# Layer stack mixing RWKV, attention, retention, MoBA, feed-forward and expert blocks

A Trainium2 kernel in Tile, and a series of changes to it. Each change is traced through the code, then its result is given.

The kernel runs a sequence of layers on 256 tokens; weights are streamed by `Stream`, split into high and low F32R halves except for the expert blocks of kind "m", and consumed in plan order by `ws.take()`. In `Mixer`, Python generators for the RWKV part, the dilated attention and the column projections are interleaved by `weave`, which fixes at build time the order in which their instructions are emitted. `solve` inverts small triangular blocks on the vector engine, passes them through the DRAM tile `xd` into `wt`, and finishes them with matmuls; `chain` then uses `wt`. PSUM is shared out as pools of one-bank tiles, among them `ps`, `rw`, `at` and `yt`. Dependencies between engines and DMA queues come from the tracked reads and writes of each tile, and from slots that are freed when their tile is finished with.

## The inputs

The reference program's inputs, by name, type and shape:

~~~text
x: float32 [1, 256, 1024]
ffn1_norm: float32 [1, 1024]
ffn1_w_gate: float32 [1, 1024, 2816]
ffn1_w_up: float32 [1, 1024, 2816]
ffn1_w_down: float32 [1, 2816, 1024]
mix_norm: float32 [1, 1024]
w_in: float32 [1, 1024, 7712]
gate_bias: float32 [1, 2048]
attn_w_up: float32 [1, 256, 1024]
rwkv_mu: float32 [1, 3360]
rwkv_w0: float32 [1, 1024]
rwkv_w2: float32 [1, 64, 1024]
rwkv_a0: float32 [1, 1024]
rwkv_a2: float32 [1, 64, 1024]
rwkv_g2: float32 [1, 160, 1024]
rwkv_k_k: float32 [1, 1024]
rwkv_k_a: float32 [1, 1024]
rwkv_r_k: float32 [1, 16, 64]
rwkv_ln_w: float32 [1, 1024]
rwkv_ln_b: float32 [1, 1024]
rwkv_w_out: float32 [1, 1024, 1024]
w_o: float32 [1, 1024, 1024]
ffn2_norm: float32 [1, 1024]
ffn2_w_gate: float32 [1, 1024, 2816]
ffn2_w_up: float32 [1, 1024, 2816]
ffn2_w_down: float32 [1, 2816, 1024]
final_norm: float32 [1024]
ret_norm_2: float32 [1, 1024]
ret_w_in_2: float32 [1, 1024, 6144]
ret_w_out_2: float32 [1, 2048, 1024]
kv_norm_2: float32 [1024]
w_kv_2: float32 [1024, 2048]
attn_norm_2: float32 [1, 1024]
w_q_2: float32 [1, 1024, 1024]
w_o_2: float32 [1, 1024, 1024]
ffn_norm_2: float32 [2, 1024]
router_group_w_2: float32 [2, 1024, 4]
router_group_b_2: float32 [2, 4]
router_expert_w_2: float32 [2, 4, 1024, 4]
router_expert_b_2: float32 [2, 4, 4]
expert_w_gate_2: float32 [2, 4, 4, 1024, 512]
expert_w_up_2: float32 [2, 4, 4, 1024, 512]
expert_w_down_2: float32 [2, 4, 4, 512, 1024]
final_norm_2: float32 [1024]
~~~

## The kernel

This version passes the check below. Parts that the changes do not touch are left out, as marked.

~~~python
from collections import deque
from contextlib import ExitStack
import concourse.bass as bass
import concourse.tile as tile
from concourse import mybir
from concourse.masks import make_identity
F32 = mybir.dt.float32
F32R = mybir.dt.float32r
AF = mybir.ActivationFunctionType
ALU = mybir.AluOpType
AX = mybir.AxisListType.X
PSUM = bass.MemoryType.PSUM
P = 128
S = 256
D = 1024
KD = D // P
F = 2816
EPS = 1e-6
def brow(ap, n=P):
    return bass.AP(ap.tensor, ap.offset, [[0, n]] + [list(d) for d in ap.ap])
def weave(*gens, extra=None):
    last = len(gens)
    gens = list(gens) + [extra] * (extra is not None)
    clock, ready, cond = 0.0, [0.0] * len(gens), [None] * len(gens)
    alive = set(range(len(gens)))
    while alive - {last}:
        free = []
        for i in sorted(alive):
            if cond[i] is not None and cond[i]():
                cond[i], ready[i] = None, clock
            if cond[i] is None:
                free.append(i)
        now = [i for i in free if ready[i] <= clock]
        if not now:
            clock = min(ready[i] for i in free)
            continue
        i = now[0]
        try:
            r = next(gens[i])
        except StopIteration:
            alive.discard(i)
            continue
        if callable(r):
            cond[i] = r
        else:
            clock += r[0]
            ready[i] = clock + r[1]
def run(gen):
    weave(gen)
class Unit:
    def __init__(self, hi, lo):
        self.h, self.l = hi, lo
    def hi(self, k, c0, c1):
        return self.h[:, k, c0:c1]
    def lo(self, k, c0, c1):
        return self.l[:, k, c0:c1]
class Stream:
# ... lines 58 to 66 left out
    def slots(self, es, name, n, **kw):
        pool = es.enter_context(
            self.net.tc.tile_pool(name=name, bufs=n, reuse_waits="tile", **kw)
        )
        tok = (pool, name)
        self.tokens.extend([tok] * n)
        return tok
    def drop(self, tok):
        self.tokens = deque(t for t in self.tokens if t is not tok)
    def halves(self, es, name, n, **kw):
        self.hp = es.enter_context(
            self.net.tc.tile_pool(name=name, bufs=n, reuse_waits="tile", **kw)
        )
        self.ahead = n
    def block(self, t, i):
        k, cols = self.blocks[i][1].shape[1:]
        return t[:, :k * cols].rearrange("p (k c) -> p k c", k=k)
    def pump(self, upto=None):
        while self.loaded < len(self.blocks) and self.tokens:
            tok = next(
                (t for t in self.tokens if t[0] not in self.temp or self.loaded < self.temp[t[0]]), None
            )
            if tok is None:
                break
            self.tokens.remove(tok)
            t = tok[0].tile([P, 2048], F32, tag=tok[1], name=tok[1])
# ... lines 93 to 96 left out
    def splits(self, upto):
        while self.split < min(upto, len(self.parts)):
            i, j, last = self.parts[self.split]
            kind, src = self.blocks[i]
            if kind == "m" or i >= self.loaded:
# ... lines 102 to 112 left out
            for x in "hl":
                u.append(
                    self.hp.tile([P, 1024], F32R, tag=x + "w", name=x + "w")[:, :k * cols].rearrange(
# ... lines 116 to 119 left out
            self.done[self.split] = Unit(*u)
            if last:
                self.tokens.append(self.raw.pop(i)[1])
            self.split += 1
    def ready(self):
        self.pump()
        self.splits(self.taken + self.ahead)
        self.pump()
# ... lines 128 to 144 left out
class Net:
    def __init__(self, ctx, tc, a):
        self.tc, self.nc, self.a, self.ctx = tc, tc.nc, a, ctx
        nc = self.nc
        self.const = ctx.enter_context(tc.tile_pool(name="const", bufs=1))
        self.small = ctx.enter_context(tc.tile_pool(name="small", bufs=4))
        self.res = ctx.enter_context(tc.tile_pool(name="res", bufs=1))
        self.xp = None
        self.ident = self.const.tile([P, P], F32, name="ident")
        make_identity(nc, self.ident)
        self.mhalf = self.const.tile([P, 8], F32, name="mhalf")
        nc.gpsimd.memset(self.mhalf, -0.5)
    def pool(self, es, name, bufs=1, **kw):
        return es.enter_context(
            self.tc.tile_pool(name=name, bufs=bufs, reuse_waits="tile", **kw)
        )
    def banks(self, es, **kw):
        for name, n in kw.items():
            pool = self.pool(es, "b" + name, n, space=PSUM)
            setattr(
                self, name,
                lambda pool=pool, name=name: pool.tile([P, 512], F32, tag=name, name=name),
            )
    def moe_consts(self, pool):
        nc, a = self.nc, self.a
        mk = lambda shape, name: pool.tile(shape, F32, name=name)
# ... lines 171 to 189 left out
    def open_x(self):
        self.xp = self.tc.tile_pool(name="xp", bufs=1, side="right", reuse_waits="tile")
        return self.xp.__enter__().tile([P, 2, D], F32, name="x")
    def close_x(self):
        self.xp.__exit__(None, None, None)
    def gains(self, es, **kw):
        self.gp = self.pool(es, "gain", 2, **kw)
    def load_gain(self, ap):
        g = self.gp.tile([P, D], F32, tag="gain", name="gain")
        self.nc.gpsimd.dma_start(g, brow(ap))
        return g
    def halve(self, hi, lo, src):
        self.nc.scalar.activation(hi, src, AF.Copy)
        self.nc.vector.tensor_tensor(lo, src, hi, op=ALU.subtract)
    def mm3(self, out, ah, al, bh, bl, start, stop):
        mm = self.nc.tensor.matmul
        mm(out, ah, bh, start=start, stop=False)
        mm(out, ah, bl, start=False, stop=False)
        mm(out, al, bh, start=False, stop=stop)
    def wst(self, out, u, nk, c0, xh, xl, k0=0, start=True, stop=True):
        for k in range(nk):
            self.mm3(
                out, u.hi(k, c0, c0 + P), u.lo(k, c0, c0 + P), xh[:, k0 + k, :], xl[:, k0 + k, :],
                start and k == 0, stop and k == nk - 1,
            )
            if k % 4 == 3 or k == nk - 1:
                yield 0.33 * (k % 4 + 1), 0.0
# ... lines 217 to 224 left out
    def normed(self, scr, x, b, *outs):
        nc = self.nc
        rs = self.small.tile([P, 1], F32, tag="rs", name="rs")
# ... lines 228 to 234 left out
    def wide(self, ps, us, xh, xl):
        for b in range(2):
            for i, u in enumerate(us):
                yield from self.wmv(
                    ps[:, b * 256:(b + 1) * 256], u, 4, 0, 256, xh, xl, b, k0=4 * i,
                    start=i == 0, stop=i == 1,
                )
    def squares(self, scr, x, b):
        nc = self.nc
        s = [self.small.tile([P, 1], F32, tag=f"ss{h}", name=f"ss{h}") for h in range(2)]
# ... lines 245 to 263 left out
    def halves_of_x(self):
        return [
            self.res.tile([P, KD, S], F32R, tag=f"x{i}", name=f"x{i}") for i in "hl"
        ]
    def add(self, x, accs, b, scale=1.0):
        for h in range(2):
            xs = x[:, b, h * 512:(h + 1) * 512]
            self.nc.vector.scalar_tensor_tensor(
                xs, accs[2 * b + h], scale, xs, op0=ALU.mult, op1=ALU.add
            )
    def down(self, accs, u, nk, xh, xl, k0, first, last):
        for b in range(2):
            for h in range(2):
                yield from self.wmv(
                    accs[2 * b + h], u, nk, h * 512, h * 512 + 512, xh, xl, b, k0=k0,
                    start=first, stop=last,
                )
    def rope(self, pool, ps, cos, sin, out, perm):
        nc = self.nc
        r = pool.tile([P, 512], F32, tag="rr", name="rr")
# ... lines 284 to 290 left out
    def softmax(self, pool, sc, scale):
        nc = self.nc
        mx = self.small.tile([P, 1], F32, tag="mx", name="mx")
        nc.vector.tensor_reduce(mx, sc, axis=AX, op=ALU.max)
        nc.vector.tensor_scalar(mx, mx, -scale, None, op0=ALU.mult)
        sm = self.small.tile([P, 1], F32, tag="sm", name="sm")
        nc.scalar.activation(sc, sc, AF.Exp, bias=mx, scale=scale, accum_out=sm)
        rl = self.small.tile([P, 1], F32, tag="rl", name="rl")
        nc.vector.reciprocal(rl, sm)
        return rl
def kcols(w, c0, c1):
    return w[:, c0:c1].rearrange("(k p) c -> p k c", p=P)
def krows(w, r0, r1, c0=0, c1=D):
    return w[r0:r1, c0:c1].rearrange("(k p) c -> p k c", p=P)
# ... lines 305 to 312 left out
class Ffn:
    def __init__(self, net, ws, xh, xl):
# ... lines 315 to 320 left out
        def up():
            hh = pool.tile([P, 2, S], F32R, tag="hh", name="hh")
            hl = pool.tile([P, 2, S], F32R, tag="hl", name="hl")
# ... lines 324 to 329 left out
            sg = pool.tile([P, 512], F32, tag="sg", name="sg")
# ... lines 331 to 334 left out
        def down(f0, h):
            for k in range(2):
                yield from net.down(
                    accs, ws.take(), 1, *h, k, f0 == 0 and k == 0, f0 + 256 == F and k == 1
                )
        prev = None
        for f0 in range(0, F, 256):
            run(up())
            if prev is not None:
                run(down(*prev))
            prev = f0, self.h
        run(down(*prev))
def mix_units(a):
    w = a["w_in"][0]
    two = lambda c: ("c", kcols(w, c, c + 2 * P))
    out = [two(5376), ("c", kcols(w, 5632, 5632 + P))]
    for q in range(4):
        out += [two(2304 + i * D + 2 * q * P) for i in (1, 0, 2)]
    out += [("k", kcols(w, c, c + 256)) for c in range(1536, 2304, 256)]
    gates = [two(5664 + i * P) for i in range(0, 16, 2)]
    out[-3:-3] = gates[:2]
    for p in range(2):
        for g in range(3):
            c = (2 * g + p) * P
            out += [("c", kcols(w, c, c + P)), ("c", kcols(w, 768 + c, 768 + c + P))]
        out += gates[3 * p + 2:3 * p + 5]
    out += [("r", krows(a["attn_w_up"][0], 0, 256))]
    out += [two_of(a["rwkv_w_out"][0], c) for c in range(0, D, 256)]
    out += [("r", krows(a["w_o"][0], k, k + 256)) for k in range(0, D, 256)]
    return out
def two_of(w, c):
    return "c", kcols(w, c, c + 2 * P)
class Mixer:
    def __init__(self, net, ws, xh, xl, xd, gd):
# ... lines 369 to 373 left out
        self.y = kp.tile([P, KD, S], F32, name="y")
        self.da = kp.tile([P, 2, S], F32, name="dat")
        rw = ExitStack()
        self.z, self.ra, self.mt, self.bkn, self.qk = {}, {}, {}, {}, {}
        with ExitStack() as zs:
            net.banks(zs, ps=2, rw=6)
            self.zp = net.pool(zs, "zp", 2, side="right")
            self.params()
            self.pool = net.pool(rw, "rwkv")
            self.dram = net.pool(rw, "rdram", space=bass.MemoryType.DRAM)
            self.gts = net.pool(zs, "gt0", 1, side="right")
            with ExitStack() as ps:
                self.pre = net.pool(ps, "prep", 2)
                self.setup()
                weave(
                    self.then(self.prep(0), self.prep(2)), self.then(self.prep(1), self.prep(3)),
                    self.then(
                        self.lora(), *(self.streams(q) for q in range(4)), self.gate_cols(0, 4)
                    ),
                )
        wt = self.wt = net.pool(rw, "wt").tile([P, 32, 96], F32, name="wt")
        self.gts = net.pool(rw, "gt", 2)
        net.banks(rw, ps=2, rw=4)
        with ExitStack() as ps:
            pool = net.pool(ps, "attn")
            net.banks(ps, at=2)
            self.attn_setup(pool)
            rest = self.then(self.wait(lambda: 1 in self.qk), self.gate_cols(10, 16))
            weave(
                self.solve(), self.attn_core(pool, 0), self.attn_core(pool, 1),
                self.then(
                    self.attn_v(), self.attn_cols(pool, 0), self.gate_cols(4, 10),
                    self.attn_cols(pool, 1),
                ),
                extra=rest,
            )
            self.attn_end()
        with ExitStack() as ps:
            self.cp = net.pool(ps, "chain", 2)
            net.banks(ps, yt=2)
            weave(self.chain(0), self.chain(1), rest)
        rw.close()
        net.banks(es, ps=4, acc=4)
        gp = net.pool(es, "gates")
        gates = gp.tile([P, 16, S], F32, name="gates")
        for i in range(0, 16, 4):
            nc.scalar.dma_start(gates[:, i:i + 4], self.gd[:, i:i + 4])
        net.gains(net.ctx, side="right")
        x = self.x = net.open_x()
        nc.scalar.dma_start(x, xd)
        yh, yl = (gp.tile([P, KD, S], F32R, name=f"y{i}") for i in "hl")
        dah, dal = (gp.tile([P, 2, S], F32R, name=f"da{i}") for i in "hl")
        net.halve(dah, dal, self.da)
        run(self.merge(gates, dah, dal, yh, yl))
        self.accs, self.bank = [net.acc() for _ in range(4)], net.ps
        for k in range(KD):
            run(net.down(self.accs, ws.take(), 1, self.xh, self.xl, k, k == 0, k == KD - 1))
        self.es = es
    def then(self, *gens):
        for g in gens:
            yield from g
    def wait(self, cond):
        yield cond
    def merge(self, gates, dah, dal, yh, yl):
        net, nc, ws = self.n, self.n.nc, self.ws
        v = lambda t: t.rearrange("p (c t) -> p c t", c=2)
        for c in range(0, KD, 2):
            net.halve(yh[:, c:c + 2], yl[:, c:c + 2], self.y[:, c:c + 2])
        for c in range(0, 16, 4):
            nc.scalar.activation(gates[:, c:c + 4], gates[:, c:c + 4], AF.Sigmoid)
        us = ws.take(2)
        for c in range(0, KD, 2):
            ps = net.ps()
            for j in range(2):
                for k, u in enumerate(us):
                    yield from net.wst(
                        ps[:, j * S:(j + 1) * S], u, 1, (c + j) * P, dah, dal, k0=k, start=k == 0, stop=k == 1
                    )
            gt = gates[:, c:c + 2, :]
            nc.vector.tensor_tensor(gt, gt, v(ps), op=ALU.mult)
        for c in range(0, KD, 2):
            ps = net.ps()
            for j in range(2):
                yield from net.wst(ps[:, j * S:(j + 1) * S], ws.take(), KD, 0, yh, yl)
            m, g1 = gates[:, KD + c:KD + c + 2, :], gates[:, c:c + 2, :]
            nc.vector.tensor_tensor(m, m, v(ps), op=ALU.mult)
            nc.vector.tensor_tensor(g1, g1, m, op=ALU.add)
            net.halve(self.xh[:, c:c + 2, :], self.xl[:, c:c + 2, :], g1)
    def params(self):
        nc, net, a = self.n.nc, self.n, self.n.a
        self.pz = [self.zp.tile([P, 2, S + 1], F32, name=f"pz{i}", bufs=1) for i in range(2)]
        for t in self.pz:
            nc.gpsimd.memset(t[:, :, 0:1], 0.0)
        self.npz = 0
        nat = self.zp.tile([P, P], F32, name="pnat", bufs=1)
        nc.gpsimd.memset(nat, 0.0)
        self.pcol, r = {}, 0
        items = [
            ("rwkv_mu", 26), ("rwkv_k_k", 8), ("rwkv_k_a", 8), ("rwkv_a0", 8), ("rwkv_r_k", 8),
            ("rwkv_ln_w", 8), ("rwkv_ln_b", 8), ("gate_bias", 16),
        ]
        for name, n in items:
            v = a[name][0]
            if len(v.shape) == 2:
                v = v.rearrange("h d -> (h d)")
            self.pcol[name] = r
            nc.gpsimd.dma_start(nat[r:r + n, :], v[0:n * P].rearrange("(j p) -> j p", p=P))
            r += n
        v = a["rwkv_mu"][0]
        nc.gpsimd.dma_start(nat[r:r + 1, 0:32], v[3328:3360].rearrange("(o p) -> o p", o=1))
        self.pcol["mu_tail"] = r
        ps = net.rw()
        nc.tensor.transpose(ps[:, 0:P], nat, net.ident)
        self.pt = self.keep.tile([P, P], F32, name="pt")
        nc.vector.tensor_copy(self.pt, ps[:, 0:P])
        self.omka = self.keep.tile([P, 8], F32, name="omka")
        nc.vector.tensor_scalar(
            self.omka, self.pt[:, self.pcol["rwkv_k_a"]:self.pcol["rwkv_k_a"] + 8], -1.0, 1.0,
            op0=ALU.mult, op1=ALU.add,
        )
    def par(self, name, j, n=P):
        c = self.pcol[name] + j
        return self.pt[:n, c:c + 1]
    def shift(self, ps, m, mus, outs):
# ... lines 498 to 502 left out
        d = self.zp.tile([P, 2, S], F32, tag="shd", name="shd", bufs=1)
# ... lines 504 to 509 left out
    def lora(self):
        net, nc, ws, kp = self.n, self.n.nc, self.ws, self.keep
        self.zz = self.zp.tile([P, S], F32, name="zz", bufs=1)
        self.sg = kp.tile([P, S], F32, name="sg")
        self.sg2 = kp.tile([32, S], F32, name="sg2")
        self.tw = self.zp.tile([65, S], F32, name="tw", bufs=1)
        nc.gpsimd.memset(self.tw[64:65, :], 1.0)
        ps = net.ps()
        for j in range(2):
            yield from net.wst(ps[:, j * S:(j + 1) * S], ws.take(), KD, 0, self.xh, self.xl)
        self.shift(ps, 2, [self.par("rwkv_mu", 24), self.par("rwkv_mu", 25)], [self.zz, self.sg])
        ps = net.ps()
        yield from net.wst(ps[:, 0:S], ws.take(), KD, 0, self.xh, self.xl)
        self.shift(ps, 1, [self.par("mu_tail", 0, 32)], [self.sg2])
        nc.scalar.activation(self.tw[0:64, :], self.zz[0:64, :], AF.Tanh)
        nc.scalar.activation(self.sg, self.sg, AF.Sigmoid)
        nc.scalar.activation(self.sg2, self.sg2, AF.Sigmoid)
    def gate_cols(self, i0, i1):
        net, nc = self.n, self.n.nc
        for i in range(i0, i1, 2):
            ps = net.ps()
            for j in range(2):
                yield from net.wst(
                    ps[:, j * S:(j + 1) * S], self.ws.take(), KD, 0, self.xh, self.xl
                )
            t = self.gts.tile([P, 2, S], F32, tag="gt", name="gt")
            for j in range(2):
                nc.scalar.activation(
                    t[:, j, :], ps[:, j * S:(j + 1) * S], AF.Identity,
                    bias=self.par("gate_bias", i + j),
                )
            nc.gpsimd.dma_start(self.gd[:, i:i + 2, :], t)
    def attn_setup(self, pool):
        nc, a = self.n.nc, self.n.a
        one = lambda shape, name: pool.tile(shape, F32, name=name)
        self.cos, self.sin = one([P, S], "cos"), one([P, S], "sin")
        msk = one([P, 3, S], "msk")
        self.msk = [msk[:, :, P:], msk]
        for t, name in (
            (self.cos, "c_cos1"), (self.sin, "c_sin1"), (msk, "c_dil")
        ):
            nc.scalar.dma_start(t, a[name])
        self.v = one([P, 2, 768], "v")
        self.dan = one([P, 2, 256], "dan")
    def attn_v(self):
        net, nc, ws = self.n, self.n.nc, self.ws
        for g in range(3):
            ps = net.ps()
            yield from net.wide(ps, ws.take(2), self.xh, self.xl)
            nc.scalar.activation(
                self.v[:, :, g * 256:(g + 1) * 256], ps.rearrange("p (b c) -> p b c", b=2), AF.Copy
            )
    def attn_cols(self, pool, p):
        net, ws = self.n, self.ws
        if p:
            yield lambda: {("core", 1, 0), ("core", 1, 1)} <= self.flags
        qk = pool.tile([P, 3, 2, S], F32, tag="qk", name="qk")
        for g in range(3):
            ps = net.ps()
            for j in range(2):
                yield from net.wst(ps[:, j * S:(j + 1) * S], ws.take(), KD, 0, self.xh, self.xl)
            net.rope(pool, ps, self.cos, self.sin, qk[:, g], ROT8)
        self.qk[p] = qk
    def attn_core(self, pool, b):
        net, nc = self.n, self.n.nc
        nk, n = (b + 1) * P, 3 * (b + 1)
        for h in range(4):
            yield lambda: h // 2 in self.qk
            if h % 2 == 0:
                yield 0.0, 2.0
            qk = self.qk[h // 2]
            r0 = 64 * (h % 2)
            sc = pool.tile([P, 3, nk], F32, tag=f"sc{b}", name="sc")
            for g0, gn in ((0, 3),) if b == 0 else ((0, 2), (2, 1)):
                ps = net.at()
                pv = ps[:, :gn * nk].rearrange("p (g k) -> p g k", g=gn)
                for g in range(gn):
                    nc.tensor.matmul(
                        pv[:, g, :], qk[r0:r0 + 64, g0 + g, 0, b * P:(b + 1) * P],
                        qk[r0:r0 + 64, g0 + g, 1, 0:nk], start=True, stop=True,
                    )
                nc.vector.tensor_tensor(
                    sc[:, g0:g0 + gn], pv, self.msk[b][:, g0:g0 + gn], op=ALU.add
                )
            rl = net.softmax(pool, sc.rearrange("p g k -> p (g k)"), 0.125)
            yield 0.65 * (b + 1), 2.5 + 2.0 * b
            pt = pool.tile([P, 3, b + 1, P], F32, tag=f"pt{b}", name="pt")
            flat = pt.rearrange("p g k t -> p (g k) t")
            for i0 in range(0, n, 4):
                m = min(4, n - i0)
                ps = net.at()
                for i in range(m):
                    g, kb = divmod(i0 + i, b + 1)
                    nc.tensor.transpose(
                        ps[:, i * P:(i + 1) * P], sc[:, g, kb * P:(kb + 1) * P], net.ident
                    )
                nc.scalar.activation(
                    flat[:, i0:i0 + m, :],
                    ps[:, :m * P].rearrange("p (i t) -> p i t", i=m), AF.Copy,
                )
            yield 0.11 * n, 1.0
            ps = net.at()
            for i in range(n):
                g, kb = divmod(i, b + 1)
                col = (4 * g + h) * 64
                nc.tensor.matmul(
                    ps[:, 0:64], flat[:, i, :], self.v[:, kb, col:col + 64],
                    start=i == 0, stop=i == n - 1,
                )
            nc.vector.tensor_scalar(
                self.dan[:, b, h * 64:(h + 1) * 64], ps[:, 0:64], rl, None, op0=ALU.mult
            )
            self.flags.add(("core", h, b))
            yield 0.22 * n, 0.0
    def attn_end(self):
        net, nc = self.n, self.n.nc
        ps = net.at()
        for c in range(2):
            for b in range(2):
                nc.tensor.transpose(
                    ps[:, c * S + b * P:c * S + b * P + P], self.dan[:, b, c * P:(c + 1) * P], net.ident
                )
        nc.scalar.activation(self.da, ps.rearrange("p (c t) -> p c t", c=2), AF.Copy)
    def setup(self):
        nc, a = self.n.nc, self.n.a
        for nm, shape in (("tri", [P, S]), ("mskm", [P, P]), ("hones", [P, P]), ("sel", [4, 2, P])):
            t = self.pre.tile(shape, F32, name=nm, bufs=1)
            nc.gpsimd.dma_start(t, a["c_" + nm])
            setattr(self, nm, t)
        pre = lambda shape, name: self.pre.tile(shape, F32, name=name, bufs=1)
        one = lambda shape, name: self.pool.tile(shape, F32, name=name)
        self.w2, self.a2 = pre([65, D], "w2"), pre([P, D], "a2")
        nc.gpsimd.dma_start(self.w2[0:64], a["rwkv_w2"][0])
        nc.gpsimd.dma_start(self.w2[64:65], a["rwkv_w0"][0:1])
        nc.gpsimd.dma_start(self.a2[64:P], a["rwkv_a2"][0])
        self.ld = self.dram.tile([64, 64, 64], F32, name="ld")
        self.xd = self.dram.tile([P, 32, 96], F32, name="xd")
        self.gc = one([P, 8, 4], "gc")
        self.uv = [one([P, 2, 2, 512], f"uv{i}") for i in range(2)]
    def streams(self, q):
        net = self.n
        out = []
        if q > 1:
            yield lambda: ("prep", q - 2) in self.flags
        for nm in "krv":
            ch = "rkv".index(nm) * 8 + 2 * q
            z = self.zp.tile([P, 2, S], F32, tag=f"z{nm}", name=f"z{nm}")
            ps = net.ps()
            for j in range(2):
                yield from net.wst(ps[:, j * S:(j + 1) * S], self.ws.take(), KD, 0, self.xh, self.xl)
            self.shift(
                ps, 2, [self.par("rwkv_mu", ch), self.par("rwkv_mu", ch + 1)], [z[:, 0], z[:, 1]]
            )
            out.append(z)
        self.z[q] = out
    def prep(self, q):
        net, nc, a, pre = self.n, self.n.nc, self.n.a, self.pre
        E = 0.6065306597126334
        tt = nc.vector.tensor_tensor
        mk = lambda shape, tag, bufs=None: pre.tile(shape, F32, tag=tag, name=tag, bufs=bufs)
        kept = lambda shape, tag: self.pool.tile(shape, F32, tag=tag, name=tag, bufs=8)
# ... lines 671 to 710 left out
        for i in range(2):
# ... lines 712 to 718 left out
            G, GI, GE = (mk([P, 2, P], t) for t in ("G", "GI", "GE"))
# ... lines 720 to 734 left out
        for i in range(2):
            J = 2 * q + i
            G, GI, GE = Gs[i]
# ... lines 738 to 765 left out
        for i in range(2):
            J = 2 * q + i
# ... lines 768 to 818 left out
    def solve(self):
        net, nc, a, wt, xd = self.n, self.n.nc, self.n.a, self.wt, self.xd
        tt, ld, mt = nc.vector.tensor_tensor, self.ld, self.mt
        with ExitStack() as ss:
            pool = net.pool(ss, "solve")
            mk = lambda shape, tag: pool.tile(shape, F32, tag=tag, name=tag)
            blk = mk([P, 32, 32], "blk")
            X = mk([P, 32, 32], "X")
            eye = a["c_eye32"]
            nc.scalar.dma_start(
                X.rearrange("p s t -> p (s t)"), bass.AP(eye.tensor, eye.offset, [[0, P], [1, 1024]])
            )
            for i in range(2):
                r = slice(i * 32, i * 32 + 32)
                nc.gpsimd.dma_start(blk[i * 64:i * 64 + 64], ld[r, :, r].rearrange("s i t -> i s t"))
            nc.gpsimd.memset(wt, 0.0)
            nc.gpsimd.dma_start(xd, wt)
            yield 0.0, 11.0
            for s in range(31):
                r, c = s + 1, 31 - s
                tv = mk([P, 256], "tmp")[:, :r * c].rearrange("p (r c) -> p r c", r=r)
                tt(
                    tv, X[:, 0:r, s].unsqueeze(2).to_broadcast([P, r, c]),
                    blk[:, s, s + 1:].unsqueeze(1).to_broadcast([P, r, c]), op=ALU.mult,
                )
                tt(X[:, 0:r, s + 1:], X[:, 0:r, s + 1:], tv, op=ALU.add)
                if s % 2:
                    yield 0.0, 1.3
            nc.vector.tensor_copy(blk[0:64], X[0:64].rearrange("p s t -> p t s"))
            for src, r, c in (
                (X[0:64], slice(0, 32), slice(0, 32)),
                (X[64:P], slice(32, 64), slice(32, 64)),
                (blk[0:64], slice(0, 32), slice(64, 96)),
            ):
                for e in range(2):
                    o = 64 * (1 - e)
                    nc.gpsimd.dma_start(
                        xd[o + r.start:o + r.stop, :, c].rearrange("s i t -> i s t"),
                        src[e * 32:e * 32 + 32],
                    )
            nc.gpsimd.dma_start(wt, xd)
            zt = mk([P, 32, 32], "blk")
            yield 0.0, 16.0
            items = [(J, h, b) for J in range(8) for h in range(2) for b in range(2)]
            fl = lambda t: t.rearrange("p i c -> p (i c)")
            for g in range(0, 32, 16):
                for e in range(2):
                    pb = 64 if e == 0 else 0
                    zp = net.rw()
                    for i in range(16):
                        J, h, b = items[g + i]
                        nc.tensor.matmul(
                            zp[pb + 32:pb + 64, i * 32:i * 32 + 32],
                            mt[J][pb:pb + 32, h * 4 + 2 * b + e, 96:P], wt[pb:pb + 32, g + i, 64:96],
                            start=True, stop=True,
                        )
                    nc.vector.tensor_copy(fl(zt[pb + 32:pb + 64, g:g + 16]), zp[pb + 32:pb + 64, :])
                yield 2.5, 0.9
            for g in range(0, 32, 16):
                for e in range(2):
                    pb = 64 if e == 0 else 0
                    wp = net.rw()
                    for i in range(16):
                        nc.tensor.matmul(
                            wp[pb:pb + 32, i * 32:i * 32 + 32], zt[pb + 32:pb + 64, g + i, :],
                            wt[pb + 32:pb + 64, g + i, 32:64], start=True, stop=True,
                        )
                    nc.scalar.activation(
                        wt[pb:pb + 32, g:g + 16, 32:64],
                        wp[pb:pb + 32, :].rearrange("p (i c) -> p i c", c=32), AF.Copy,
                    )
                yield 2.5, 0.9
    def chain(self, half):
        net, nc, a, pool = self.n, self.n.nc, self.n.a, self.cp
        tt = nc.vector.tensor_tensor
        ra, mt, bkn = ([t[4 * half + j] for j in range(4)] for t in (self.ra, self.mt, self.bkn))
        uv, wt, gc = self.uv[half], self.wt[:, 16 * half:16 * half + 16], self.gc[:, 4 * half:4 * half + 4]
        mk = lambda shape, tag, bufs=None: pool.tile(shape, F32, tag=tag, name=tag, bufs=bufs)
        heads = [(j, h, (2 * j + h) * 64) for j in range(4) for h in range(2)]
# ... lines 898 to 906 left out
        def add_state(o, j, n, i):
            if st is not None:
                nc.tensor.matmul(
                    o[:, j * P:(j + 1) * P], ra[j][:, n, i, :],
                    st[:, j].rearrange("p h v -> p (h v)"), start=True, stop=False,
                )
        for n in range(4):
# ... lines 914 to 916 left out
            for j, h, c in heads:
                if h == 0:
                    add_state(ps[pb:pb + 64, :], j, n, 1)
                nc.tensor.matmul(
                    ps[pb:pb + 64, c:c + 64], mt[j][pk:pk + 64, h * 4 + n, 64:P],
                    uv[pk:pk + 64, b, e, c:c + 64], start=st is None, stop=st is None or h == 1,
                )
            rhs = mk([P, 512], "rhs")
# ... lines 925 to 927 left out
            for j, h, c in heads:
                nc.tensor.matmul(
                    ps[pb:pb + 64, c:c + 64], wt[pb:pb + 64, j * 4 + h * 2 + b, 0:64],
                    rhs[pb:pb + 64, c:c + 64], start=True, stop=True,
                )
            nc.vector.tensor_copy(uv[pb:pb + 64, b, e, :], ps[pb:pb + 64, :])
            yield 0.9, 1.0
            if n < 3:
# ... lines 936 to 943 left out
                for h in range(2):
                    r = slice(64 * h, 64 * h + 64)
                    gb = gc[r, :, n].unsqueeze(2).to_broadcast([64, 4, 64])
                    if st is None:
                        tt(new[r, :, h, :], pv[r], gb, op=ALU.mult)
                    else:
# ... lines 950 to 953 left out
            for j, h, c in heads:
                if h == 0:
                    add_state(yt[64 * e:64 * e + 64, :], j, n, 0)
                nc.tensor.matmul(
                    yt[64 * e:64 * e + 64, c:c + 64], mt[j][:, h * 4 + n, 0:64], uv[:, b, e, c:c + 64],
                    start=st is None, stop=st is None or h == 1,
                )
            if n < 3:
# ... lines 962 to 965 left out
        for j in range(4):
            J = half * 4 + j
# ... lines 968 to 974 left out
    def groupnorm(self, yt, b, J0):
# ... lines 976 to 978 left out
        mu = pool.tile([P, 8], F32, tag="mu", name="mu")
        nc.vector.tensor_reduce(mu, hv(yt), axis=AX, op=ALU.add)
        nc.vector.tensor_scalar(mu, mu, 1.0 / 64, None, op0=ALU.mult)
        yc = pool.tile([P, 512], F32, tag="yc", name="yc")
        nc.vector.tensor_tensor(hv(yc), hv(yt), bc(mu), op=ALU.subtract)
        sq = pool.tile([P, 512], F32, tag="rhs", name="ysq")
        nc.scalar.activation(sq, yc, AF.Square)
        yield 0.0, 2.5
        var = pool.tile([P, 8], F32, tag="var", name="var")
# ... lines 988 to 1005 left out
    def down(h):
        out.extend(("r", krows(wo, h * 512 + k, h * 512 + k + 256)) for k in (0, 256))
# ... lines 1008 to 1015 left out
class Retention:
    def __init__(self, net, ws, xh, xl):
# ... lines 1018 to 1022 left out
        one = lambda shape, name: pool.tile(shape, F32, name=name, bufs=1)
# ... lines 1024 to 1028 left out
        def main():
            for h in range(4):
                yield from self.cols(h)
                if h:
                    yield from self.down(h - 1)
            yield from self.down(3)
        def cores():
            for h in range(4):
                yield from self.core(h)
        weave(cores(), main())
    def cols(self, h):
        net, nc, ws, pool = self.net, self.net.nc, self.ws, self.pool
        for nm in "qk":
# ... lines 1042 to 1044 left out
            q = pool.tile([P, 2, S], F32, tag="q0", name="q0", bufs=1)
            r = pool.tile([P, 2, S], F32, tag="q1", name="q1", bufs=1)
            o = pool.tile([P, 2, S], F32, tag="r" + nm, name="r" + nm)
# ... lines 1048 to 1054 left out
        for nm, fn in (("v", AF.Copy), ("g", AF.Silu)):
            t = pool.tile([P, 2, 512], F32, tag=nm, name=nm)
# ... lines 1057 to 1063 left out
    def core(self, h):
# ... lines 1065 to 1068 left out
        pt = pool.tile([P, 3 * P], F32, tag="pt", name="pt")
# ... lines 1070 to 1081 left out
        y = pool.tile([P, 2, 512], F32, tag="y", name="y", bufs=1)
        yh = pool.tile([P, 4, S], F32R, tag="yh", name="yh")
        yl = pool.tile([P, 4, S], F32R, tag="yl", name="yl")
        for b in range(2):
# ... lines 1086 to 1089 left out
            ss = pool.tile([P, 1], F32, tag="ss", name="ss")
# ... lines 1091 to 1102 left out
    def down(self, h):
        net = self.net
        yield lambda: h in self.yt
        for k in range(4):
            yield from net.down(
                self.accs, self.ws.take(), 1, *self.yt[h], k, h == 0 and k == 0, h == 3 and k == 3
            )
# ... lines 1110 to 1117 left out
class Moba:
    def __init__(self, net, ws, xn2, xh, xl):
# ... lines 1120 to 1123 left out
        one = lambda shape, name, dt=F32: pool.tile(shape, dt, name=name, bufs=1)
# ... lines 1125 to 1146 left out
        def q():
            for c in range(4):
                yield from self.turned(self.q, xh, xl, c)
                self.qdone = 2 * c + 2
# ... lines 1151 to 1157 left out
        def both():
            yield from q()
            yield from out()
        weave(*core, both())
    def turned(self, dst, xh, xl, only=None):
        net = self.net
        for c in range(4) if only is None else (only,):
            ps = net.ps()
            for j in range(2):
                yield from net.wst(ps[:, j * S:(j + 1) * S], self.ws.take(), KD, 0, xh, xl)
            net.rope(self.pool, ps, self.cos, self.sin, dst[:, 2 * c:2 * c + 2, :], ROT16)
    def core(self, par):
        net, nc, pool = self.net, self.net.nc, self.pool
        for h in range(par, 8, 2):
            yield lambda: self.qdone > h
            yield 0.0, 2.5
            pt = pool.tile([P, 3, P], F32, tag="pt", name="pt")
            scs = []
            for b in range(2):
# ... lines 1177 to 1181 left out
                sc = pool.tile([P, nk], F32, tag=f"sc{b}", name="sc")
# ... lines 1183 to 1217 left out
class Moe:
    def __init__(self, net, ws, x, l, settle):
# ... lines 1220 to 1222 left out
        with ExitStack() as es:
            with ExitStack() as rs:
                rp = net.pool(rs, "xn", side="right")
                xn = rp.tile([P, 2, D], F32, name="xn")
                settle(rp, xn)
# ... lines 1228 to 1233 left out
                with ExitStack() as ts:
                    self.route(net.pool(ts, "xt", side="right"), xn)
                net.halve(self.xh, self.xl, xn)
            pool = self.pool
# ... lines 1238 to 1245 left out
    def overflow(self, x):
        tc, nc = self.net.tc, self.net.nc
        n = nc.values_load(self.cnt[0:1, 0:1], min_val=0, max_val=S)
        with tc.If(n > 64):
            for r in range(1, 4):
                src = iter(moe_units(self.net.a, self.l))
                def fetch():
                    out = []
                    for _ in range(2):
                        u = next(src)[1]
                        t = self.slots.tile([P, 2048], F32, tag="wo", name="wo")
                        v = t.rearrange("p (k c) -> p k c", k=u.shape[1])
# ... lines 1258 to 1261 left out
    def one(self, shape, name, dt=F32):
        return self.pool.tile(shape, dt, name=name, bufs=1)
    def route(self, rp, xn):
# ... lines 1265 to 1267 left out
        xt = rp.tile([P, KD, S], F32, name="xt")
# ... lines 1269 to 1356 left out
    def experts(self, x, rnd, fetch):
        net, nc, a, l, pool = self.net, self.net.nc, self.net.a, self.l, self.pool
        dn = pool.tile([P, 2, 16, 64], F32R, tag="disp", name="disp", bufs=1)
# ... lines 1360 to 1369 left out
        dt = pool.tile([P, 8, S], F32R, tag="dispt", name="dispt", bufs=1)
# ... lines 1371 to 1379 left out
        cs = pool.tile([P, 8], F32, tag="cs", name="cs", bufs=1)
        ps = net.ps()
        for p in range(8):
            for b in range(2):
# ... lines 1384 to 1386 left out
                )
        pv = ps[:, 0:16].rearrange("p (e two) -> p e two", two=2)
        for i in range(2):
            r = slice(64 * i, 64 * i + 64)
            nc.vector.tensor_copy(cs[r, :], pv[r, :, i])
        accs = [net.acc() for _ in range(4)]
        def gather(p):
            xg = pool.tile([P, KD, S], F32, tag="xg", name="xg")
# ... lines 1395 to 1417 left out
        for p in range(8):
# ... lines 1419 to 1433 left out
            sg = pool.tile([P, 512], F32, tag="sg", name="sg")
# ... lines 1435 to 1437 left out
            )
            if prev is not None:
                scatter(*prev)
            if p % 2 == 1 and p < 7:
                xg = gather(p + 1)
            ht = pool.tile([P, 4, P], F32, tag="ht", name="ht")
# ... lines 1444 to 1460 left out
            yh = pool.tile([P, 2, 512], F32R, tag="yh", name="yh", bufs=1)
            yl = pool.tile([P, 2, 512], F32R, tag="yl", name="yl", bufs=1)
# ... lines 1463 to 1466 left out
        for b in range(2):
            net.add(x, accs, b)
ROT8 = list(range(8, 16)) + list(range(0, 8)) + list(range(16, 32))
ROT16 = list(range(16, 32)) + list(range(0, 16))
def consts():
    import numpy as np
# ... lines 1473 to 1475 left out
    def rope(theta, half, inv, dh, reps):
        ang = t.astype(f)[None, :] * inv.astype(f)[:, None]
        cos, sin = np.ones((dh, S), f), np.zeros((dh, S), f)
        cos[:half] = cos[half:2 * half] = np.cos(ang).astype(f)
        sin[:half], sin[half:2 * half] = -np.sin(ang).astype(f), np.sin(ang).astype(f)
        return np.tile(cos, (reps, 1)), np.tile(sin, (reps, 1))
# ... lines 1482 to 1496 left out
    c["c_mskm"] = np.tile(np.concatenate([le, lt], 1), (2, 1)).astype(f)
# ... lines 1498 to 1518 left out
    c["c_iota"] = np.tile(np.arange(64, dtype=f), (P, 1))
    c["c_w4"] = np.tile(np.array([4, 3, 2, 1], f), (P, 1))
    c["c_eye32"] = np.eye(32, dtype=f)
    return c
def body(tc, a, out, phases=None):
    nc = tc.nc
    on = lambda n: phases is None or n in phases
    with ExitStack() as ctx:
        ctx.enter_context(tc.manual_schedule())
        net = Net(ctx, tc, a)
        dp = ctx.enter_context(tc.tile_pool(name="spill", bufs=1, space=bass.MemoryType.DRAM))
        xd = dp.tile([P, 2, D], F32, name="xd")
        gd = dp.tile([P, 16, S], F32, name="gd")
# ... lines 1532 to 1539 left out
        ws = Stream(net, plan)
        ws.slots(ctx, "wa", 2, side="right")
        ws.halves(ctx, "hl", 3, side="right")
        x = net.open_x()
        xv = a["x"][0].rearrange("(b p) d -> p b d", p=P)
# ... lines 1545 to 1561 left out
        def gain(n):
            if n not in tiles:
                tiles[n] = net.load_gain(gains[n])
            return tiles[n]
        def next_gains(n):
            i = next(i for i, ns in enumerate(order) if n in ns)
            if n != "mix" and i + 1 < len(order):
                for m in order[i + 1]:
                    gain(m)
        last = [None]
        def settled(b):
            if last[0] is not None:
                net.add(x, last[0].accs, b, last[0].scale)
        def close():
            if last[0] is not None:
                last[0].es.close()
            last[0] = None
        def renorm(name, before=None, also=None):
            with ExitStack() as es:
                pool = net.pool(es, "norm")
                xn = pool.tile([P, 2, D], F32, name="xn")
                if last[0] is None:
                    net.banks(es, nb=4)
                bank = net.nb if last[0] is None else last[0].bank
                xh, xl = net.halves_of_x()
                for b in range(2):
                    settled(b)
                    if before is not None:
                        net.normed(xn, x, b, (gain(before), x))
                    outs = [(gain(name), xn)]
                    if also is not None:
                        outs.append((gain(also[0]), also[1]))
                    net.normed(xn, x, b, *outs)
# ... lines 1595 to 1609 left out
        with ExitStack() as es:
# ... lines 1611 to 1614 left out
            if on("ffn1"):
                tok = ws.slots(es, "wb", 9)
                ws.temp[tok[0]] = 33
                ws.pump()
                last[0] = Ffn(net, ws, *renorm("ffn1"))
                ws.drop(tok)
            if on("mix"):
# ... lines 1622 to 1626 left out
        if on("mix"):
            nc.gpsimd.dma_start(xd, x)
            net.close_x()
            last[0] = Mixer(net, ws, *xs, xd, gd)
            x = last[0].x
        with ExitStack() as es:
            if last[0] is not None and on("ffn2"):
                xs = renorm("ffn2")
            elif last[0] is not None:
                for b in range(2):
                    settled(b)
# ... lines 1638 to 1640 left out
            if on("ffn2"):
                last[0] = Ffn(net, ws, *(xs if on("mix") else renorm("ffn2")))
            if on("ret"):
                xs = renorm("ret", "fin1" if on("fin1") else None)
                last[0] = Retention(net, ws, *xs)
            if on("moe1"):
                moe("moe1", 0)
            if on("moba"):
                with ExitStack() as gs:
                    gp = net.pool(gs, "xn2", side="right")
                    xn2 = gp.tile([P, 2, D], F32, name="xn2")
                    xs = renorm("moba", None, ("moba2", xn2))
                    last[0] = Moba(net, ws, xn2, *xs)
            if on("moe2"):
                moe("moe2", 1)
            with ExitStack() as fs:
                scr = net.pool(fs, "fin").tile([P, 2, D], F32, name="scr")
# ... lines 1658 to 1666 left out
def kernel(**inputs):
# ... lines 1668 to 1672 left out
    for name, v in {**inputs, **consts()}.items():
        v = _np.ascontiguousarray(v)
        arrays[f"in_{name}"] = v
        args[name] = nc.dram_tensor(f"in_{name}", v.shape, mybir.dt.from_np(v.dtype), kind="ExternalInput").ap()
    out = nc.dram_tensor("out", (1, S, D), F32, kind="ExternalOutput").ap()
# ... lines 1678 to 1681 left out
~~~

## The check

Each version is built for the chip and then run in the instruction-level simulator with its race detector on. The run must end, and the outputs must be finite and agree with the reference within bounds. A version can fail by a data race (a PSUM bank conflict among them), a semaphore race, a deadlock, NaN or inf, wrong values, a read of memory that it has not written, or a refusal by the build. The simulator fills memory that was never written with NaN and refuses most reads of bytes that still belong to an earlier tile. Tile gives a tile its slot at its first write; tiles of one tag take their slots in the order in which the code first writes them, while other ready work may be reordered; a deadlock over slots is found when the kernel is built.

## Change 1, to the kernel above

~~~diff
--- before.py
+++ after.py
@@ -831,9 +831,7 @@
             for i in range(2):
                 r = slice(i * 32, i * 32 + 32)
                 nc.gpsimd.dma_start(blk[i * 64:i * 64 + 64], ld[r, :, r].rearrange("s i t -> i s t"))
-            nc.gpsimd.memset(wt, 0.0)
-            nc.gpsimd.dma_start(xd, wt)
-            yield 0.0, 11.0
+            yield 0.0, 7.0
             for s in range(31):
                 r, c = s + 1, 31 - s
                 tv = mk([P, 256], "tmp")[:, :r * c].rearrange("p (r c) -> p r c", r=r)
@@ -842,8 +840,8 @@
                     blk[:, s, s + 1:].unsqueeze(1).to_broadcast([P, r, c]), op=ALU.mult,
                 )
                 tt(X[:, 0:r, s + 1:], X[:, 0:r, s + 1:], tv, op=ALU.add)
-                if s % 2:
-                    yield 0.0, 1.3
+                if s % 3 == 2:
+                    yield 0.0, 2.0
             nc.vector.tensor_copy(blk[0:64], X[0:64].rearrange("p s t -> p t s"))
             for src, r, c in (
                 (X[0:64], slice(0, 32), slice(0, 32)),
~~~

The change deletes the memset of `wt` and its copy to `xd` from `solve`, and makes the elimination loop yield at other steps with other delays. Two things are to be checked: whether every part of `xd` that `dma_start(wt, xd)` reads has been written, and whether the order that `weave` now emits keeps `solve`, `attn_core` and the column generators free of a wait cycle.

`self.xd = self.dram.tile([P, 32, 96], F32, name="xd")` holds 128 × 32 × 96 = 393216 elements. With the copy from `wt` gone, its writers are the six block DMAs of `solve`, with `o = 64 * (1 - e)`. Rows 0:32 and 64:96 receive columns 0:32 from `X[0:64]` and 64:96 from `blk[0:64]`; rows 32:64 and 96:128 receive columns 32:64 from `X[64:P]`. Each moves 32 × 32 × 32 elements, 196608 together. `nc.gpsimd.dma_start(wt, xd)` reads all 393216, so half of what it reads was never written.

A chip is harmed too: `chain` multiplies by `wt[pb:pb + 64, j * 4 + h * 2 + b, 0:64]`, which includes rows 32:64 of columns 0:32, where zeros are needed and leftover DRAM arrives.

The new yields bring no cycle. `solve` yields no condition and holds no PSUM tile across a yield. Heads 0 and 1 wait for `qk[0]`, `attn_cols(pool, 1)` for head 1, heads 2 and 3 for `qk[1]`. The unwritten half of `xd` decides: the read of it fails.

Verdict: it produces NaN or inf.

Result: the version produced NaN or inf.

~~~text
NonfiniteError: xd_2066 has 196608 nan elements, 50%
~~~

## Change 2, to the kernel above

~~~diff
--- before.py
+++ after.py
@@ -352,12 +352,11 @@
         out += [two(2304 + i * D + 2 * q * P) for i in (1, 0, 2)]
     out += [("k", kcols(w, c, c + 256)) for c in range(1536, 2304, 256)]
     gates = [two(5664 + i * P) for i in range(0, 16, 2)]
-    out[-3:-3] = gates[:2]
     for p in range(2):
         for g in range(3):
             c = (2 * g + p) * P
             out += [("c", kcols(w, c, c + P)), ("c", kcols(w, 768 + c, 768 + c + P))]
-        out += gates[3 * p + 2:3 * p + 5]
+        out += gates[4 * p:4 * p + 4]
     out += [("r", krows(a["attn_w_up"][0], 0, 256))]
     out += [two_of(a["rwkv_w_out"][0], c) for c in range(0, D, 256)]
     out += [("r", krows(a["w_o"][0], k, k + 256)) for k in range(0, D, 256)]
@@ -381,37 +380,35 @@
             self.params()
             self.pool = net.pool(rw, "rwkv")
             self.dram = net.pool(rw, "rdram", space=bass.MemoryType.DRAM)
-            self.gts = net.pool(zs, "gt0", 1, side="right")
             with ExitStack() as ps:
                 self.pre = net.pool(ps, "prep", 2)
                 self.setup()
                 weave(
                     self.then(self.prep(0), self.prep(2)), self.then(self.prep(1), self.prep(3)),
-                    self.then(
-                        self.lora(), *(self.streams(q) for q in range(4)), self.gate_cols(0, 4)
-                    ),
+                    self.then(self.lora(), *(self.streams(q) for q in range(4))),
                 )
         wt = self.wt = net.pool(rw, "wt").tile([P, 32, 96], F32, name="wt")
+        nc.gpsimd.memset(wt, 0.0)
+        nc.gpsimd.dma_start(self.xd, wt)
         self.gts = net.pool(rw, "gt", 2)
         net.banks(rw, ps=2, rw=4)
         with ExitStack() as ps:
             pool = net.pool(ps, "attn")
             net.banks(ps, at=2)
             self.attn_setup(pool)
-            rest = self.then(self.wait(lambda: 1 in self.qk), self.gate_cols(10, 16))
+            gates = self.gate_cols()
             weave(
                 self.solve(), self.attn_core(pool, 0), self.attn_core(pool, 1),
                 self.then(
-                    self.attn_v(), self.attn_cols(pool, 0), self.gate_cols(4, 10),
+                    self.attn_v(), self.attn_cols(pool, 0), self.part(gates, 16),
                     self.attn_cols(pool, 1),
                 ),
-                extra=rest,
             )
             self.attn_end()
         with ExitStack() as ps:
             self.cp = net.pool(ps, "chain", 2)
             net.banks(ps, yt=2)
-            weave(self.chain(0), self.chain(1), rest)
+            weave(self.chain(0), self.chain(1), gates)
         rw.close()
         net.banks(es, ps=4, acc=4)
         gp = net.pool(es, "gates")
@@ -432,8 +429,9 @@
     def then(self, *gens):
         for g in gens:
             yield from g
-    def wait(self, cond):
-        yield cond
+    def part(self, gen, n):
+        for _ in range(n):
+            yield next(gen)
     def merge(self, gates, dah, dal, yh, yl):
         net, nc, ws = self.n, self.n.nc, self.ws
         v = lambda t: t.rearrange("p (c t) -> p c t", c=2)
@@ -524,9 +522,9 @@
         nc.scalar.activation(self.tw[0:64, :], self.zz[0:64, :], AF.Tanh)
         nc.scalar.activation(self.sg, self.sg, AF.Sigmoid)
         nc.scalar.activation(self.sg2, self.sg2, AF.Sigmoid)
-    def gate_cols(self, i0, i1):
+    def gate_cols(self):
         net, nc = self.n, self.n.nc
-        for i in range(i0, i1, 2):
+        for i in range(0, 16, 2):
             ps = net.ps()
             for j in range(2):
                 yield from net.wst(
@@ -548,7 +546,7 @@
         for t, name in (
             (self.cos, "c_cos1"), (self.sin, "c_sin1"), (msk, "c_dil")
         ):
-            nc.scalar.dma_start(t, a[name])
+            nc.gpsimd.dma_start(t, a[name])
         self.v = one([P, 2, 768], "v")
         self.dan = one([P, 2, 256], "dan")
     def attn_v(self):
@@ -825,15 +823,13 @@
             blk = mk([P, 32, 32], "blk")
             X = mk([P, 32, 32], "X")
             eye = a["c_eye32"]
-            nc.scalar.dma_start(
+            nc.gpsimd.dma_start(
                 X.rearrange("p s t -> p (s t)"), bass.AP(eye.tensor, eye.offset, [[0, P], [1, 1024]])
             )
             for i in range(2):
                 r = slice(i * 32, i * 32 + 32)
                 nc.gpsimd.dma_start(blk[i * 64:i * 64 + 64], ld[r, :, r].rearrange("s i t -> i s t"))
-            nc.gpsimd.memset(wt, 0.0)
-            nc.gpsimd.dma_start(xd, wt)
-            yield 0.0, 11.0
+            yield 0.0, 7.0
             for s in range(31):
                 r, c = s + 1, 31 - s
                 tv = mk([P, 256], "tmp")[:, :r * c].rearrange("p (r c) -> p r c", r=r)
@@ -842,8 +838,8 @@
                     blk[:, s, s + 1:].unsqueeze(1).to_broadcast([P, r, c]), op=ALU.mult,
                 )
                 tt(X[:, 0:r, s + 1:], X[:, 0:r, s + 1:], tv, op=ALU.add)
-                if s % 2:
-                    yield 0.0, 1.3
+                if s % 3 == 2:
+                    yield 0.0, 2.0
             nc.vector.tensor_copy(blk[0:64], X[0:64].rearrange("p s t -> p t s"))
             for src, r, c in (
                 (X[0:64], slice(0, 32), slice(0, 32)),
~~~

The change regroups the gate columns into one `gate_cols` generator advanced by `part`, zeroes `wt` and `xd` before the attention phase, moves loads to the gpsimd queue and retimes `solve`. Two things are to be checked: whether the `ws.take()` calls follow the order of `mix_units`, and whether the `net.ps()` tile pending when `part` stops after 16 yields can be released without blocking `attn_cols`.

`wst` with `nk` = `KD` = 8 yields at k = 3 and k = 7, so one pass of `gate_cols` gives 2 × 2 = 4 yields and two takes. `self.part(gates, 16)` therefore covers i = 0, 2, 4, 6: eight 128-column units. `mix_units` lists the three "k" blocks, six blocks for p = 0, `gates[0:4]` (eight units), six for p = 1, then `gates[4:8]`. The consumers are `attn_v`, `attn_cols(pool, 0)`, `part`, `attn_cols(pool, 1)` and the rest of `gates` beside `chain`, so every take meets its own weights.

At the sixteenth yield the second `wst` of i = 6 has emitted its last matmul, while the two activations reading that tile are not yet emitted. It holds one of the two `ps` slots. In this weave only the column generator allocates from `ps`, and the pool hands out any free slot. Each g of `attn_cols` uses the other slot, and `net.rope` follows before the next g's matmuls. `weave(self.chain(0), self.chain(1), gates)` resumes `gates` with those activations, which release the held slot. The zeroing copy to `xd` is emitted before the block DMAs, whose tracked overlapping writes wait for it.

Verdict: it passes the check.

Result: the version passed the check.

## Change 3, to the kernel above

~~~diff
--- before.py
+++ after.py
@@ -392,6 +392,8 @@
                     ),
                 )
         wt = self.wt = net.pool(rw, "wt").tile([P, 32, 96], F32, name="wt")
+        nc.gpsimd.memset(wt, 0.0)
+        nc.gpsimd.dma_start(self.xd, wt)
         self.gts = net.pool(rw, "gt", 2)
         net.banks(rw, ps=2, rw=4)
         with ExitStack() as ps:
@@ -548,7 +550,7 @@
         for t, name in (
             (self.cos, "c_cos1"), (self.sin, "c_sin1"), (msk, "c_dil")
         ):
-            nc.scalar.dma_start(t, a[name])
+            nc.gpsimd.dma_start(t, a[name])
         self.v = one([P, 2, 768], "v")
         self.dan = one([P, 2, 256], "dan")
     def attn_v(self):
@@ -825,15 +827,13 @@
             blk = mk([P, 32, 32], "blk")
             X = mk([P, 32, 32], "X")
             eye = a["c_eye32"]
-            nc.scalar.dma_start(
+            nc.gpsimd.dma_start(
                 X.rearrange("p s t -> p (s t)"), bass.AP(eye.tensor, eye.offset, [[0, P], [1, 1024]])
             )
             for i in range(2):
                 r = slice(i * 32, i * 32 + 32)
                 nc.gpsimd.dma_start(blk[i * 64:i * 64 + 64], ld[r, :, r].rearrange("s i t -> i s t"))
-            nc.gpsimd.memset(wt, 0.0)
-            nc.gpsimd.dma_start(xd, wt)
-            yield 0.0, 11.0
+            yield 0.0, 7.0
             for s in range(31):
                 r, c = s + 1, 31 - s
                 tv = mk([P, 256], "tmp")[:, :r * c].rearrange("p (r c) -> p r c", r=r)
~~~

The change zeroes `wt` and `xd` right after `wt` is created, issues the loads of `cos`, `sin`, `msk` and `X` from gpsimd, and shortens a delay in `solve`. Two things are to be checked: whether the zeros reach `xd` before `solve` writes its blocks there, and whether the gpsimd queue's new order leaves no instruction waiting on one behind it.

The copy `nc.gpsimd.dma_start(self.xd, wt)` is emitted right after the memset it reads, before the attention weave begins. The six block DMAs into `xd` come in `solve` after 31 elimination steps. All are gpsimd DMAs, and the Trainium skill, "DMA: Bandwidth & Descriptors", says one queue does not order two DMAs; a wait on the first one's completion does. `xd` is a pool tile whose overlapping writes are tracked, so each block DMA waits for the copy. `nc.gpsimd.dma_start(wt, xd)` likewise waits for the copy's read of `wt` and for all seven writes of `xd`.

On gpsimd the order is now memset, copy, `cos`, `sin`, `msk`, `X`, then two `blk` loads. The destinations are first tiles of one-slot tags. Their memory can only be waiting for tiles of pools already closed, and the first `weave` exhausted all three generators before `wt` was made, so those tiles' users were emitted earlier. The `gd` stores and block writes behind the loads are needed by none of them. The 7.0 delay falls where `solve` holds no PSUM tile.

Verdict: it passes the check.

Result: the version passed the check.

## Change 4, on top of change 2

~~~diff
--- before.py
+++ after.py
@@ -18,12 +18,11 @@
 EPS = 1e-6
 def brow(ap, n=P):
     return bass.AP(ap.tensor, ap.offset, [[0, n]] + [list(d) for d in ap.ap])
-def weave(*gens, extra=None):
-    last = len(gens)
-    gens = list(gens) + [extra] * (extra is not None)
+def weave(*gens):
+    gens = list(gens)
     clock, ready, cond = 0.0, [0.0] * len(gens), [None] * len(gens)
     alive = set(range(len(gens)))
-    while alive - {last}:
+    while alive:
         free = []
         for i in sorted(alive):
             if cond[i] is not None and cond[i]():
@@ -546,7 +545,7 @@
         for t, name in (
             (self.cos, "c_cos1"), (self.sin, "c_sin1"), (msk, "c_dil")
         ):
-            nc.gpsimd.dma_start(t, a[name])
+            nc.scalar.dma_start(t, a[name])
         self.v = one([P, 2, 768], "v")
         self.dan = one([P, 2, 256], "dan")
     def attn_v(self):
@@ -823,7 +822,7 @@
             blk = mk([P, 32, 32], "blk")
             X = mk([P, 32, 32], "X")
             eye = a["c_eye32"]
-            nc.gpsimd.dma_start(
+            nc.scalar.dma_start(
                 X.rearrange("p s t -> p (s t)"), bass.AP(eye.tensor, eye.offset, [[0, P], [1, 1024]])
             )
             for i in range(2):
~~~

The change removes the `extra` argument from `weave`, which now runs until every generator ends, and issues the loads of `cos`, `sin`, `msk` and `X` from the scalar queue. Two things are to be checked: whether every remaining call of `weave` works without `extra`, and whether those loads can wait for their slots without holding up scalar work on which the slots' release depends.

In the version it starts from, a call without `extra` sets `last = len(gens)`, an index that `alive` never contains, so `while alive - {last}` already ran until `alive` was empty. The printed calls are `weave(gen)` in `run`, the three in `Mixer`, `weave(cores(), main())` and `weave(*core, both())`; none passes `extra`. `while alive:` gives them the same loop. In particular `gates` ends inside the chain weave, before `rw.close()`.

`cos`, `sin` and `msk` are one-slot tiles of the pool `attn`, and `X` is one of the pool `solve`; none has an earlier tile of its own tag. For its slot each load can wait only for tiles of closed pools that lay in the same memory. Their users were emitted by the end of the first `weave`, which ran every generator to its end; any activation among them stands ahead of the loads on the scalar queue. The activations behind the loads, such as those of `attn_v`, `attn_core` and `gate_cols`, touch tiles of pools still open. No release needed by a load stands behind it.

Verdict: it passes the check.

Result: the version passed the check.

## Change 5, on top of change 4

~~~diff
--- before.py
+++ after.py
@@ -545,7 +545,7 @@
         for t, name in (
             (self.cos, "c_cos1"), (self.sin, "c_sin1"), (msk, "c_dil")
         ):
-            nc.scalar.dma_start(t, a[name])
+            nc.gpsimd.dma_start(t, a[name])
         self.v = one([P, 2, 768], "v")
         self.dan = one([P, 2, 256], "dan")
     def attn_v(self):
@@ -822,13 +822,15 @@
             blk = mk([P, 32, 32], "blk")
             X = mk([P, 32, 32], "X")
             eye = a["c_eye32"]
-            nc.scalar.dma_start(
+            nc.gpsimd.dma_start(
                 X.rearrange("p s t -> p (s t)"), bass.AP(eye.tensor, eye.offset, [[0, P], [1, 1024]])
             )
             for i in range(2):
                 r = slice(i * 32, i * 32 + 32)
                 nc.gpsimd.dma_start(blk[i * 64:i * 64 + 64], ld[r, :, r].rearrange("s i t -> i s t"))
-            yield 0.0, 7.0
+            nc.gpsimd.memset(wt, 0.0)
+            nc.gpsimd.dma_start(xd, wt)
+            yield 0.0, 11.0
             for s in range(31):
                 r, c = s + 1, 31 - s
                 tv = mk([P, 256], "tmp")[:, :r * c].rearrange("p (r c) -> p r c", r=r)
@@ -837,8 +839,8 @@
                     blk[:, s, s + 1:].unsqueeze(1).to_broadcast([P, r, c]), op=ALU.mult,
                 )
                 tt(X[:, 0:r, s + 1:], X[:, 0:r, s + 1:], tv, op=ALU.add)
-                if s % 3 == 2:
-                    yield 0.0, 2.0
+                if s % 2:
+                    yield 0.0, 1.3
             nc.vector.tensor_copy(blk[0:64], X[0:64].rearrange("p s t -> p t s"))
             for src, r, c in (
                 (X[0:64], slice(0, 32), slice(0, 32)),
~~~

The change zeroes `wt` and `xd` again inside `solve`, moves the loads of `cos`, `sin`, `msk` and `X` to gpsimd, and retimes the yields of `solve`. Two things are to be checked: whether the second zeroing of `xd` is ordered before the block writes from `X` and `blk`, and whether the retimed `weave` order lets every `ps`, `rw` and `at` tile get its slot.

The version it starts from already emits a memset of `wt` and a copy to `xd` before the attention weave. The added pair stands before `yield 0.0, 11.0`, thus before the elimination loop and the six block DMAs. The second memset overwrites `wt`, which the first copy reads, so it waits for that copy; the second copy waits for the memset and for the first write of `xd`. Every block DMA writes part of `xd` after the second copy in the code, and that tracked overlap makes it wait for the copy's completion. The zeros cannot land on top of a block.

In this weave `rw` has four slots and only `solve` uses it; each `zp` or `wp` is read before the next yield. The two cores share two `at` slots and also read each tile before yielding. `ps` has two slots: after 16 yields of `part` one holds the tile of i = 6, and `attn_cols` passes its three tiles through the other, with `net.rope` after each. The yields on `s % 2` fall where `solve` holds no PSUM tile, so they leave no PSUM slot held.

Verdict: it passes the check.

Result: the version passed the check.

## Change 6, on top of change 4

~~~diff
--- before.py
+++ after.py
@@ -545,7 +545,7 @@
         for t, name in (
             (self.cos, "c_cos1"), (self.sin, "c_sin1"), (msk, "c_dil")
         ):
-            nc.scalar.dma_start(t, a[name])
+            nc.gpsimd.dma_start(t, a[name])
         self.v = one([P, 2, 768], "v")
         self.dan = one([P, 2, 256], "dan")
     def attn_v(self):
@@ -822,7 +822,7 @@
             blk = mk([P, 32, 32], "blk")
             X = mk([P, 32, 32], "X")
             eye = a["c_eye32"]
-            nc.scalar.dma_start(
+            nc.gpsimd.dma_start(
                 X.rearrange("p s t -> p (s t)"), bass.AP(eye.tensor, eye.offset, [[0, P], [1, 1024]])
             )
             for i in range(2):
~~~

The change issues the loads of `cos`, `sin`, `msk` and `X` from the gpsimd queue instead of the scalar queue. Two things are to be checked: whether those loads, queued behind the memset of `wt` and its copy to `xd`, wait on nothing that follows them on gpsimd, and whether `rope`, `attn_core` and `solve` read these tiles only after the loads have landed.

On gpsimd the order becomes: memset of `wt`, copy to `xd`, `cos`, `sin`, `msk`, `X`, two `blk` loads. The memset waits for earlier tiles in the memory of `wt`, the copy for the memset. Each moved load reads an input in DRAM and writes a one-slot tile with no earlier tile of its tag. What lay in that memory belongs to pools already closed, and the first `weave` had run every generator to its end, so its users were all emitted before. Behind the loads come the `gd` stores of `gate_cols` and the block DMAs into `xd`; they use `gt` tiles, `X`, `blk` and `xd`, none of which the loads need released.

`attn_setup` runs before the weave starts, and `solve` emits the load of `X` before its first multiply. `net.rope` is given `self.cos` and `self.sin`, `attn_core` adds `self.msk[b]`, both views of one `msk` tile, and `solve` multiplies from `X`. Each is a tracked read of a tile written by a DMA, so the reader waits for that DMA's full completion count, whichever queue issued it.

Verdict: it passes the check.

Result: the version passed the check.

## Change 7, to the kernel above

~~~diff
--- before.py
+++ after.py
@@ -548,7 +548,7 @@
         for t, name in (
             (self.cos, "c_cos1"), (self.sin, "c_sin1"), (msk, "c_dil")
         ):
-            nc.scalar.dma_start(t, a[name])
+            nc.gpsimd.dma_start(t, a[name])
         self.v = one([P, 2, 768], "v")
         self.dan = one([P, 2, 256], "dan")
     def attn_v(self):
~~~

The change issues the loads of `cos`, `sin` and `msk` in `attn_setup` from the gpsimd queue instead of the scalar queue. Two things are to be checked: whether each load waits until the earlier tiles in the memory of the `attn` pool are finished with, and whether the gpsimd work queued behind these loads, such as the `blk` loads and `gd` stores, is not needed for them to start.

`attn_setup` creates `cos`, `sin` and `msk` in the pool `attn`, opened with one slot per tag after the pools `prep`, `zp` and `gt0` were closed. A tile gets its slot at its first write, and here that write is the load. The load carries the wait for whatever tile lay there before, on gpsimd as on scalar. All users of those older tiles were emitted by the end of the first `weave`, which runs until its three generators end. Readers such as `net.rope` and the add of `self.msk[b]` then wait for the load itself.

Behind the three loads gpsimd receives the `blk` loads, the memset of `wt`, the copy to `xd`, the block DMAs and the `gd` stores of `gate_cols(4, 10)`. They use the pools `solve`, `wt` and `gt` and the DRAM tiles `ld`, `xd` and `gd`; all three SBUF pools are open while `attn` is, so they share no memory with it. The loads read only inputs. The `gd` stores of `gate_cols(0, 4)`, which empty the old `gt0` slot, stand ahead of the loads. Nothing behind a load is needed for it to start.

Verdict: it passes the check.

Result: the version passed the check.

## Change 8, on top of change 4

~~~diff
--- before.py
+++ after.py
@@ -355,7 +355,7 @@
         for g in range(3):
             c = (2 * g + p) * P
             out += [("c", kcols(w, c, c + P)), ("c", kcols(w, 768 + c, 768 + c + P))]
-        out += gates[4 * p:4 * p + 4]
+    out += [two(5664 + i * P) for i in range(0, 16, 2)]
     out += [("r", krows(a["attn_w_up"][0], 0, 256))]
     out += [two_of(a["rwkv_w_out"][0], c) for c in range(0, D, 256)]
     out += [("r", krows(a["w_o"][0], k, k + 256)) for k in range(0, D, 256)]
@@ -545,7 +545,7 @@
         for t, name in (
             (self.cos, "c_cos1"), (self.sin, "c_sin1"), (msk, "c_dil")
         ):
-            nc.scalar.dma_start(t, a[name])
+            nc.gpsimd.dma_start(t, a[name])
         self.v = one([P, 2, 768], "v")
         self.dan = one([P, 2, 256], "dan")
     def attn_v(self):
@@ -822,7 +822,7 @@
             blk = mk([P, 32, 32], "blk")
             X = mk([P, 32, 32], "X")
             eye = a["c_eye32"]
-            nc.scalar.dma_start(
+            nc.gpsimd.dma_start(
                 X.rearrange("p s t -> p (s t)"), bass.AP(eye.tensor, eye.offset, [[0, P], [1, 1024]])
             )
             for i in range(2):
~~~

The change lists all gate blocks in `mix_units` after both groups of attention columns, and moves the loads of `cos`, `sin`, `msk` and `X` to gpsimd. Two things are to be checked: whether each `ws.take()` in `part(gates, 16)` and `attn_cols` receives the weights meant for it, and whether the moved loads wait on nothing queued behind them on gpsimd.

The consumers still run as `attn_v`, `attn_cols(pool, 0)`, `part(gates, 16)`, `attn_cols(pool, 1)`, then the rest of `gates` beside `chain`. `part` spans 16 yields; each `wst` yields at k = 3 and k = 7, so that is eight takes. `mix_units` now lists six units for p = 0, six for p = 1, then sixteen gate units. `part` therefore receives the six query and key units of p = 1 and gate units 0 and 1. `attn_cols(pool, 1)` then takes gate units 2 to 7. The remaining eight takes get units 8 to 15, their own.

Every one of these units is eight 128-row chunks by 128 columns of `w_in`, so shapes agree and nothing stops. But gate columns 0 to 5 of `gd` are built from attention weights, columns 6 and 7 from gate units 0 and 1, and heads 2 and 3 attend with gate projections.

The moved loads write first tiles of one-slot tags from inputs; their memory's earlier users were emitted by the end of the first, exhausted `weave`, so they wait on nothing behind them. The swapped weights reach `merge` through `gates` and `self.da`, and the output is wrong.

Verdict: it gives wrong values.

Result: the version gave wrong values.

~~~text
output 0 (1, 256, 1024): relative error 6.018e-01 (under 2e-2 is asked for); farthest at (0, 186, 968): 3.9200260639190674 for -0.9640101790428162
~~~
